# A change to a kernel

A Trainium2 kernel in raw Bass. Each change is traced through the code before it is run; then its result is given, and at the end why.

## The inputs

From the reference program:

~~~python
D_MODEL = 1024
BATCH = 1
SEQ = 256
DEPTH = 1
HEAD_DIM = 64
MOBA_HEADS = 8
MOBA_WIDTH = MOBA_HEADS * HEAD_DIM
MOBA_BLOCK = 256
MOBA_TOPK = 3
MOBA_Q_CHUNK = 16
DIFF_HEADS = 4
DIFF_QK_DIM = HEAD_DIM
DIFF_V_DIM = 2 * HEAD_DIM
DIFF_WIDTH = DIFF_HEADS * DIFF_V_DIM
MIX_WIDTH = MOBA_WIDTH + DIFF_WIDTH
IN_SPLITS = (MOBA_WIDTH, MOBA_WIDTH, MOBA_WIDTH,
             DIFF_HEADS * 2 * DIFF_QK_DIM, DIFF_HEADS * 2 * DIFF_QK_DIM, DIFF_WIDTH)
IN_COLS = sum(IN_SPLITS)
ATTN_Q_BLOCK = 128
ROPE_THETA = 10000.0
EPS = 1e-6
NEG_INF = -1e30
PEER_HEADS = 8
PEER_NKEYS = 128
PEER_EXPERTS = PEER_NKEYS * PEER_NKEYS
PEER_DK = 256
PEER_HALF = PEER_DK // 2
PEER_TOPK = 16
PEER_TOK_CHUNK = 128
MEM_LEN = 256
N_BRANCH = 3
MIX_W = D_MODEL // 2
CONV_K = 3
SB_HEADS = 8
SB_HEAD_DIM = MIX_W // SB_HEADS
SB_BLOCK = 128
RET_HEADS = 4
RET_HEAD_DIM = MIX_W // RET_HEADS
RET_CHUNK = 128
XA_HEADS = 4
XA_HEAD_DIM = D_MODEL // XA_HEADS
D_FF = 4 * D_MODEL
ROPE_BASE = 10000.0
def setup_inputs(seed=0):
    out = dict(first_inputs(seed))
    for name, value in second_inputs(seed + 1).items():
        if name != "x":
            out[name + "_2"] = value
    return out
def setup_inputs(seed=0):
    import zlib
    import numpy as np
    out = dict(_drawn_inputs(seed))
    spreads = {}
    factors = {'attn_norm': 3.49,
     'q_norm_moba': 6.968,
     'k_norm_moba': 8.0,
     'q_norm_diff': 8.0,
     'k_norm_diff': 8.0,
     'lambda_k1': 183.936,
     'lambda_q2': 7.039,
     'lambda_k2': 8.0,
     'moba_out_gain': 7.491,
     'diff_out_gain': 8.0,
     'ffn_norm': 8.0,
     'norm_mix_g_2': 3.257,
     'b_gate_2': 8.0,
     'conv_b_2': 7.764,
     'ret_norm_g_2': 8.0,
     'norm_xa_g_2': 8.0,
     'norm_mem_g_2': 8.0,
     'norm_mlp_g_2': 16.607,
     'final_g_2': 21.632,
     'lambda_q1': 64.0}
    for name, (base, spread) in spreads.items():
        noise = np.random.default_rng([zlib.crc32(name.encode()), seed]).standard_normal(out[name].shape)
        drawn = base * np.exp(spread * noise) if base else spread * noise
        out[name] = __import__('jax').numpy.asarray(drawn.astype(out[name].dtype))
    for name, factor in factors.items():
        out[name] = (out[name] * factor).astype(out[name].dtype)
    return out
~~~

## The kernel

This version passes the check below. Parts that the changes do not touch are left out, as marked.

~~~python
from contextlib import ExitStack
import numpy as np
import concourse.bass as bass
from concourse import mybir
F32 = mybir.dt.float32
F32R = mybir.dt.float32r
U32 = mybir.dt.uint32
ALU = mybir.AluOpType
ACT = mybir.ActivationFunctionType
AX = mybir.AxisListType.X
P = 128
D = 1024
KT = D // P
T = 256
TT = T // P
EPS = 1e-6
NEG = -1e30
LAMBDA_INIT = 0.2
RING = 4
CHUNK = 1024
SC = 384
PEER_H, PEER_K, NKEY = 8, 16, 128
EXPERTS = NKEY * NKEY
UNITS = TT * PEER_H
# ... lines 25 to 39 stand in the diff
N_CHUNKS = 0
for _name, _n in STREAM:
    FIRST[_name] = N_CHUNKS
    N_CHUNKS += _n
C1 = {}
_c = 0
for _name, _n in [("ident", 128), ("iota", 128), ("g_attn", 8), ("g_ffn", 8), ("g_mix", 8), ("g_mem", 8),
                  ("g_xa", 8), ("g_mlp", 8), ("g_heads", 8), ("g_ret", 4), ("conv_w", 12), ("conv_b", 4),
                  ("b_gate", 24)]:
    C1[_name] = (_c, _n)
    _c += _n
N_C1 = _c
C2 = {}
_c = 0
for _name, _n in [("cos", 128), ("sin", 128), ("gains", 384), ("lams", 256), ("mask", SC)]:
    C2[_name] = (_c, _n)
    _c += _n
N_C2 = _c
C3 = {}
_c = 0
for _name, _n in [("cos", 256), ("sin", 256), ("decay", 4 * SC), ("mask", SC), ("tri", 128), ("ones", 128)]:
    C3[_name] = (_c, _n)
# ... lines 62 to 68 stand in the diff
NORMS = ["attn", "mem", "ffn", "mix", "xa", "mlp", "final"]
UNSCALED = ("ffn", "xa", "mlp")
SUMS = {_name: sorted(_parts, key=lambda part: part[1]) if _name in UNSCALED else _parts
        for _name, _parts in HALVES.items()}
def plan():
    order = []
    def add(key, chunk=None):
        order.append((key, chunk))
    def norm(name):
        for g in range(4):
            add((name, "hT", g))
    def natural(name, n_cols, kc, first):
        for n in range(n_cols):
            for t in range(TT):
                early = name in BEFORE.values() and n == n_cols - 1 and t == 0
                add((name, n, t), None if early else first + (n + 1) * kc - 1)
    def transposed(name, n, first):
        for c in range(n):
            add((name, c), first + 2 * c + 1)
    norm("attn")
    natural("w_in", 6, 4, FIRST["w_in"])
    norm("mem")
    for g in range(4):
# ... lines 92 to 100 stand in the diff
        if 3 <= step < 15:
# ... lines 102 to 110 stand in the diff
    norm("ffn")
    for h in range(PEER_H + 1):
        if h < PEER_H:
# ... lines 114 to 125 stand in the diff
    for w in range(2):
        for hp in range(2):
            add(("rT", w, hp))
    for h in range(8):
        add(("z", h))
    transposed("in_conv", 6, FIRST["in_conv"])
    for h in range(4):
        add(("rs", h))
    for c in range(6):
        add(("in_gate", c), FIRST["in_gate"] + 2 * c + 1)
    for h in range(4):
        add(("ro", h))
    for h in range(8):
        add(("cum", h))
    for c in range(6, 12):
        add(("in_gate", c), FIRST["in_gate"] + 2 * c + 1)
# ... lines 142 to 147 left out
    for n in range(3):
        for c in range(2):
            for half in range(2):
                add(("branch", n, c, half), FIRST["branch"] + 4 * n + 2 * c + half)
    natural("w_o", 2, 4, FIRST["w_o"])
    norm("xa")
    transposed("xq", 4, FIRST["xq"])
# ... lines 155 to 161 left out
    natural("xo", 2, 4, FIRST["xo"])
    norm("mlp")
    transposed("mlp_up", 16, FIRST["mlp_up"])
    natural("mlp_down", 2, 16, FIRST["mlp_down"])
    table, results, last = {}, 0, -1
    for n, (key, chunk) in enumerate(order):
        last = chunk if chunk is not None else last
        results += chunk is None
        table[key] = (n, chunk, results, last)
    return table
DVE_CHUNKS = [FIRST["w_in"] + 3, FIRST["w_in"] + 5]
def sums_before(name, t):
    count = sum(len(HALVES.get(m, "tt")) for m in NORMS[:NORMS.index(name)])
    if name not in HALVES:
        return count + t + 1
# ... lines 177 to 188 stand in the diff
        if name in NORMS:
            keys += [(name, "hT", g) for g in range(4)]
        else:
            keys += [(name, g) for g in range(2 if name in ("reT", "sbT") else 4)]
    return {key: i + 1 for i, key in enumerate(keys)}
def build(nc, x_in, mem_in, stream, sub_keys, experts, ffn_rows, c1_in, c2_in, c3_in, fg_in, out):
    at = plan()
    with ExitStack() as ctx:
        sems = {}
        def S(name):
            if name not in sems:
                sems[name] = ctx.enter_context(nc.semaphore(name))
            return sems[name]
        start = -(-nc.sbuf_base // 32) * 32
        place = [0]
        def tensor_at(name, shape, dtype, off):
            return nc.alloc_sbuf_tensor_at(name, [P] + shape, dtype, offset=start + 4 * off)
        def tensor(name, shape, dtype=F32):
            off = place[0]
            place[0] += -(-int(np.prod(shape)) // 8) * 8
            assert start + 4 * place[0] <= nc.sbuf_usable_end
            return tensor_at(name, shape, dtype, off)
        ring = tensor("ring", [RING, CHUNK])
        w_hi = tensor("w_hi", [RING, CHUNK], F32R)
        w_lo = tensor("w_lo", [RING, CHUNK], F32R)
        hT_at = place[0]
        hT_hi = tensor("hT_hi", [KT, T], F32R)
        hT_lo = tensor("hT_lo", [KT, T], F32R)
        xs = tensor("x_res", [TT, D])
# ... lines 218 to 220 left out
        arena_at = place[0]
# ... lines 222 to 229 left out
        slot_loaded = [S(f"slot_loaded{s}") for s in range(RING)]
        bank_evacuated = [S(f"bank_evacuated{b}") for b in range(8)]
        chunk_done, result_done = S("chunk_done"), S("result_done")
        def A(off, n):
            return arena[:, off:off + n]
# ... lines 235 to 250 left out
        hT_1 = [(first_hT[:, 0, k, :], first_hT[:, 1, k, :]) for k in range(KT)]
        hT_of = {m: hT_1 if m == "ffn" else hT for m in NORMS}
        xn = tiles(A(0, 2048))
        proj1 = [tiles(A(2048 + 1024 * g, 1024)) for g in range(6)]
        qn, t1, t2 = A(8192, 1024), A(9216, 1024), A(10240, 1024)
        qkT = [A(11264 + 1024 * g, 1024).rearrange("p (h t) -> p h t", h=4) for g in range(4)]
        c2 = A(15360, N_C2)
        o_c2 = {k: c2[:, o:o + n] for k, (o, n) in C2.items()}
        pm = A(16640, 16 * SC).rearrange("p (m n) -> p m n", m=16)
        sq1 = [A(16640 + 1024 * g, 1024) for g in range(4)]
        pT = A(22784, 12 * SC).rearrange("p (m n) -> p m n", m=12)
        att = tiles(A(27392, 2048))
# ... lines 263 to 269 stand in the diff
        lam = stats(8)
        o_ss, o_rs = stats(24), stats(24)
        ghead = stats(8)
        gain_rows = A(31488, 1024)
        queryT = A(6144, 1024).rearrange("p (h w t) -> p h w t", h=2, w=2)
        subk = A(8192, 2048).rearrange("p (j n) -> p j n", j=16)
        scores = A(10240, 4096).rearrange("p (h t w n) -> p h t w n", h=8, t=TT, w=2)
        top_s = A(14336, 32).rearrange("p (w n) -> p w n", w=2)
        top_u = A(14368, 32).bitcast(U32).rearrange("p (w n) -> p w n", w=2)
        top_f = A(14400, 32).rearrange("p (w n) -> p w n", w=2)
        pos_u = A(14432, 16).bitcast(U32)
# ... lines 281 to 295 left out
        assert len(rows_buf) == GATHERS
# ... lines 297 to 310 left out
        o_c3 = {k: A(a + o - first, n) for k, (o, n) in C3.items()
# ... lines 312 to 330 left out
        def take(eng, key):
            n, chunk, results, _ = at[key]
            if chunk is None:
                eng.wait_ge(result_done, results)
            else:
                eng.wait_ge(chunk_done, chunk + 1)
# ... lines 337 to 342 left out
        def used_by(eng, slot):
            n_tile = PEER_H * PEER_K
            if slot % n_tile == n_tile - 1:
                eng.wait_ge(result_done, at[("y", slot // n_tile, 1)][2])
            else:
                eng.wait_ge(S("slot_used"), slot - slot // n_tile + 1)
# ... lines 349 to 361 left out
        def nat_keys(name):
            if name == "y":
                return [(("y", t, half), t, slice(512 * half, 512 * half + 512))
                        for t in range(TT) for half in range(2)]
            return [((name, n, t), t, slice(512 * n, 512 * n + 512)) for n in range(2) for t in range(TT)]
        ADDED = {"ffn": "w_out", "mix": "y", "xa": "w_o", "mlp": "xo", "final": "mlp_down"}
        seq = {m: i for i, m in enumerate(NORMS)}
        scaled_seq = {m: i for i, m in enumerate(m for m in NORMS if m not in UNSCALED)}
        kv_park = nc.dram_tensor("kv_park", (P, 8, 512), F32).ap()
        block = ctx.enter_context(nc.Block())
        @block.sync
        def _(sp):
            for t in range(TT):
                sp.dma_start(xs[:, t, :], x_in[:, t, :]).then_inc(S(f"x_loaded{t}"), 16)
            for c in range(RING):
# ... lines 377 to 379 left out
            with sp.Fori(1, N_CHUNKS // RING) as it:
                for s in range(RING):
                    sp.wait_ge(S("lo_made"), it * RING + (s - RING + 1))
                    sp.dma_start(ring[:, s, :], stream[it * RING + s]).then_inc(slot_loaded[s], 16)
# ... lines 384 to 388 left out
        def _(pe):
            def weight(c, cols):
                return w_hi[:, c % RING, cols], w_lo[:, c % RING, cols]
# ... lines 392 to 397 left out
            def natural(name, kc, n, lhs, first, ready=None):
                out_t = [open_bank(pe, (name, n, t)) for t in range(TT)]
                def pair(i, t):
                    for kk in range(2):
                        k = 2 * i + kk
                        mm = product(out_t[t][:, :], [part[:, t * P:(t + 1) * P] for part in lhs(k)],
                                     weight(first + n * kc + i, slice(kk * 512, (kk + 1) * 512)),
                                     k == 0, k == 2 * kc - 1)
                    return mm
                tail = RING if at[(name, n, 0)][1] is None else 0
                for i in range(kc - tail):
                    wait_weight(first + n * kc + i)
                    if ready:
                        ready(i)
                    for t in range(TT):
                        mm = pair(i, t)
                    mm.then_inc(chunk_done, 1)
                if tail:
                    for i in range(kc - tail, kc):
                        wait_weight(first + n * kc + i)
                        mm = pair(i, 0)
                    mm.then_inc(result_done, 1)
                    for i in range(kc - tail, kc):
                        pair(i, 1).then_inc(chunk_done, 1)
            def transposed_into(out_, c, ready, rhs):
# ... lines 423 to 426 left out
                mm.then_inc(chunk_done, 1)
            def transposed(name, pair, ready=None, rhs=lambda k: hT[k]):
                bank = open_bank(pe, (name, pair))
                for j in range(2):
                    c = FIRST[name] + 2 * pair + j
                    wait_weight(c)
                    transposed_into(bank[:, j * T:(j + 1) * T], c, ready if j == 0 else None, rhs)
# ... lines 434 to 438 left out
            def norm(name, src):
                four = [open_bank(pe, (name, "hT", g)) for g in range(4)]
                for t in range(TT):
                    if name in UNSCALED:
                        for key, tile, _ in nat_keys(ADDED[name]):
# ... lines 444 to 456 left out
            def h_(k):
# ... lines 458 to 462 left out
            for n in range(6):
                natural("w_in", 4, n, h_, FIRST["w_in"], normed("attn") if n == 0 else None)
            norm("mem", memn)
            for g in range(4):
                pe.wait_ge(S("roped"), g + 1)
                for half in range(2):
                    turn(("qkT", g, half), [proj1[g][:, t, p * P:(p + 1) * P]
                                            for p in (2 * half, 2 * half + 1) for t in range(TT)])
# ... lines 471 to 482 left out
                    pe.wait_ge(S("exps"), u + 1)
                else:
                    pe.wait_ge(S("diffed"), u - 7)
                m = maps_of(u)[0]
                turn(("pT", u), [pm[:, m, i * P:(i + 1) * P] for i in range(3)])
            def attend(key, probs, v, w):
                bank = open_bank(pe, key)
                pe.matmul(bank[:, 0:w], probs[:, 0:P], v[0], start=True, stop=True)
                pe.matmul(bank[:, w:2 * w], probs[:, P:2 * P], v[0], start=True, stop=False)
                pe.matmul(bank[:, w:2 * w], probs[:, 2 * P:SC], v[1], start=False, stop=True)\
                  .then_inc(result_done, 1)
# ... lines 494 to 509 stand in the diff
                if 3 <= step < 15:
                    turn_probs(step - 3)
                if step >= 4:
                    u = step - 4
# ... lines 514 to 520 stand in the diff
            for n in range(2):
                natural("w_out", 4, n, h_1, FIRST["w_out"],
                        (lambda g: wait_evacuated(pe, ("mixT", g))) if n == 0 else None)
            norm("ffn", xs)
            pe.wait_ge(S("subk_loaded"), 16)
            def sub_scores(h):
                wait_evacuated(pe, ("query", h))
                bank = open_bank(pe, ("sub", h))
                for t in range(TT):
                    for w in range(2):
                        i = 2 * t + w
                        mm = pe.matmul(bank[:, i * P:(i + 1) * P], queryT[:, h % 2, w, t * P:(t + 1) * P],
                                       subk[:, 2 * h + w, :], start=True, stop=True)
                mm.then_inc(result_done, 1)
            for h in range(PEER_H + 1):
                if h < PEER_H:
                    transposed("query", h, normed("ffn") if h == 0 else None, h_1)
                if h > 0:
                    sub_scores(h - 1)
            for t in range(TT):
                y_banks = [open_bank(pe, ("y", t, half)) for half in range(2)]
# ... lines 542 to 549 stand in the diff
                                       rows_buf[BUFFER[slot]][:, D + 512 * half:D + 512 * half + 512],
                                       start=(i == 0), stop=(i == n_tile - 1))
                        if i == n_tile - 1:
                            mm.then_inc(result_done, 1)
                    if i < n_tile - 1:
                        mm.then_inc(S("slot_used"), 1)
            norm("mix", xn)
            for n in range(5):
                natural("in_nat", 4, n, h_, FIRST["in_nat"], normed("mix") if n == 0 else None)
            for c in range(4):
                transposed("in_sqk", c)
            for w in range(2):
# ... lines 562 to 620 left out
            for n in range(3):
# ... lines 622 to 624 left out
                for c in range(2):
                    for half in range(2):
                        ch = FIRST["branch"] + 4 * n + 2 * c + half
                        bank = open_bank(pe, ("branch", n, c, half))
# ... lines 629 to 634 left out
                        mm.then_inc(chunk_done, 1)
            for n in range(2):
                natural("w_o", 4, n, h_, FIRST["w_o"], (lambda g: pe.wait_ge(S("merged"), g + 1)) if n == 0 else None)
            norm("xa", xs)
            for c in range(4):
                transposed("xq", c, normed("xa") if c == 0 else None)
# ... lines 641 to 665 left out
            for n in range(2):
                natural("xo", 4, n, h_, FIRST["xo"], (lambda g: wait_evacuated(pe, ("xo_h", g))) if n == 0 else None)
            norm("mlp", xs)
            for c in range(16):
                transposed("mlp_up", c, normed("mlp") if c == 0 else None)
            for n in range(2):
                natural("mlp_down", 16, n, lambda k: (hid_hl[:, 0, k, :], hid_hl[:, 1, k, :]), FIRST["mlp_down"],
                        (lambda i: pe.wait_ge(S("hidden"), i + 1)) if n == 0 else None)
        @block.scalar
        def _(act):
            own = Own(act, "act_own")
            made = [0]
            def hi_parts(last):
                while made[0] <= min(last, N_CHUNKS - 1):
                    c = made[0]
                    act.wait_ge(slot_loaded[c % RING], 16 * (c // RING + 1))
                    if c >= RING:
                        act.wait_ge(chunk_done, c - RING + 1)
                    nc.scalar.activation(w_hi[:, c % RING, :], ring[:, c % RING, :], ACT.Copy)\
                      .then_inc(S("hi_made"), 1)
                    made[0] += 1
            def hi_before(key):
                last = at[key][3]
                hi_parts(last + RING - 1 if last >= 0 else 1)
            def copy_out(key, dst, scale=1.0, n=512, last=True, src=None):
                hi_before(key)
                bank = take(act, key)
                ins = nc.scalar.activation(dst, bank[:, 0:n] if src is None else src(bank), ACT.Copy, scale=scale)
                if last:
                    ins.then_inc(evac_sem(key), 1)
# ... lines 696 to 702 left out
            def sumsq(name, src, junk, of=range(TT)):
# ... lines 704 to 710 left out
                last = LAST[BEFORE[name]]
                hi_parts(last - 1)
                for i, (n, t) in enumerate(SUMS[name]):
                    if t not in of:
                        continue
                    hi_parts(last - 1 if n == 0 and name != "mix" else last if t == 0 else last + RING - 1)
# ... lines 717 to 722 left out
            def sub_out(h):
                hi_before(("sub", h))
                act.wait_ge(S("rstd"), 2 * seq["ffn"] + TT)
                bank = take(act, ("sub", h))
                for t in range(TT):
                    ins = nc.scalar.activation(scores[:, h, t, :, :], bank[:, 256 * t:256 * t + 256], ACT.Copy,
                                               scale=rstd["ffn"][:, t:t + 1])
# ... lines 730 to 738 left out
            for n in range(6):
                for t in range(TT):
                    hi_before(("w_in", n, t))
                    bank = take(act, ("w_in", n, t))
# ... lines 743 to 745 left out
                    else:
                        copy_out(("w_in", n, t), proj1[n][:, t, :])
# ... lines 748 to 751 left out
                    act.wait_ge(S("mem_loaded"), 16)
                    sumsq("mem", mem, memn)
            norm_out("mem", con("g_mem"))
            for g in range(4):
                for half in range(2):
                    copy_out(("qkT", g, half), qkT[g][:, 2 * half:2 * half + 2, :])
            def exps(m):
                act.wait_ge(S("maxes"), m + 1)
                nc.scalar.activation(pm[:, m, 0:P], pm[:, m, 0:P], ACT.Exp, bias=nmax[:, 2 * m:2 * m + 1],
                                     accum_out=psums[:, 2 * m:2 * m + 1])
                nc.scalar.activation(pm[:, m, P:SC], pm[:, m, P:SC], ACT.Exp, bias=nmax[:, 2 * m + 1:2 * m + 2],
                                     accum_out=psums[:, 2 * m + 1:2 * m + 2]).then_inc(S("exps"), 1)
# ... lines 764 to 796 stand in the diff
            norm_out("ffn", con("g_ffn"))
            sumsq("ffn", xs, xn, (1,))
            for h in range(PEER_H + 1):
                if h < PEER_H:
                    if h >= 2:
                        wait_evacuated(act, ("sub", h - 2))
                    copy_out(("query", h), queryT[:, h % 2, :, :])
                if h > 0:
                    sub_out(h - 1)
            hi_parts(LAST["query"] + RING)
            def gate_exps(u):
# ... lines 808 to 811 left out
            def weigh(slot, count=BATCH):
                act.wait_ge(S("dots"), slot + count)
                g = gelus[:, slot % 16:slot % 16 + count]
                own.link(nc.scalar.activation(g, dots[:, slot:slot + count], ACT.Gelu))
                act.wait_ge(S("gates_ready"), slot // PEER_K + 1)
                for i in range(slot, slot + count):
                    own.mark(nc.scalar.activation(w_slot[:, i % 16:i % 16 + 1], gelus[:, i % 16:i % 16 + 1],
                                                  ACT.Copy, scale=gates[:, i:i + 1]))
                own.sync()
                for i in range(slot, slot + count):
                    if i >= DIAGS:
                        used_by(act, i - DIAGS)
                    nc.scalar.activation(diag[:, i % DIAGS, :], ident, ACT.Copy,
                                         scale=w_slot[:, i % 16:i % 16 + 1]).then_inc(S("diag_made"), 1)
            for u in range(UNITS):
                if u == 0:
                    for first in range(2):
# ... lines 829 to 837 stand in the diff
                        for i, count in LAST_BATCHES:
                            weigh(i, count)
                    if b == 2 and u + 2 < UNITS:
                        gate_exps(u + 2)
# ... lines 842 to 848 stand in the diff
            for n in range(5):
                for t in range(TT):
                    copy_out(("in_nat", n, t), nat2[n][:, t, :])
            for c in range(4):
                copy_out(("in_sqk", c), sqkT[:, c // 2, 2 * (c % 2):2 * (c % 2) + 2, :])
            for w in range(2):
                for hp in range(2):
                    copy_out(("rT", w, hp), rT[w][:, 2 * hp:2 * hp + 2, :])
            for q in range(2):
                hi_parts(LAST["in_sqk"] + RING + 2 * q)
                act.wait_ge(S("abs_ready"), q + 1)
# ... lines 860 to 862 left out
            for c in range(6):
                copy_out(("in_conv", c), cv[:, c // 2, 2 * (c % 2):2 * (c % 2) + 2, :])
# ... lines 865 to 876 left out
            for h in range(4):
                copy_out(("ro", h), o_ret[:, :, h * P:(h + 1) * P], n=2 * P,
# ... lines 879 to 884 left out
            for q in range(2):
                copy_out(("so", q), o_stick[:, :, 256 * q:256 * q + 256].rearrange("p t (h d) -> p t h d", h=4),
# ... lines 887 to 894 left out
            act.dma_start(A(8192, 4096), kv_park.rearrange("p i n -> p (i n)")).then_inc(S("kv_loaded"), 16)
            sumsq("xa", xs, xn2, (0,))
            norm_out("xa", con("g_xa"))
            sumsq("xa", xs, xn2, (1,))
            for c in range(4):
                copy_out(("xq", c), xqT[:, 2 * c:2 * c + 2, :])
# ... lines 901 to 909 left out
            for h in range(5):
                if h < 4:
                    copy_out(("xpT", h), xpT[:, h, :, :])
# ... lines 913 to 915 left out
            sumsq("mlp", xs, xn2, (0,))
            norm_out("mlp", con("g_mlp"))
            sumsq("mlp", xs, xn2, (1,))
# ... lines 919 to 927 left out
            sumsq("final", xs, xn2)
        @block.gpsimd
        def _(pool):
# ... lines 931 to 935 left out
            def norm_tile(name, t):
                pool.wait_ge(S("sumsq"), sums_before(name, t))
                dst, first = rstd[name][:, t:t + 1], ss[name][:, 0, t:t + 1]
                if name in HALVES:
                    own.link(nc.gpsimd.tensor_scalar(first, first, 1.0 / D, EPS, ALU.mult, ALU.add))
                    own.link(nc.gpsimd.tensor_scalar(dst, ss[name][:, 1, t:t + 1], 1.0 / D, first, ALU.mult, ALU.add))
                else:
                    own.link(nc.gpsimd.tensor_scalar(dst, first, 1.0 / D, EPS, ALU.mult, ALU.add))
                nc.gpsimd.tensor_tensor(dst, dst, minus_half[:, 0:1], ALU.pow).then_inc(S("rstd"), 1)
            def norm(name):
                if name in BEFORE:
                    lo_parts(LAST[BEFORE[name]] + (RING if name in UNSCALED else 0))
                norm_tile(name, 0)
                if name in BEFORE:
                    lo_parts(LAST[BEFORE[name]] + RING - 2)
                norm_tile(name, 1)
            made = [0]
            def lo_part(slot, c):
                pool.wait_ge(S("hi_made"), c + 1)
                nc.gpsimd.tensor_tensor(w_lo[:, slot, :], ring[:, slot, :], w_hi[:, slot, :].bitcast(F32),
                                        ALU.subtract).then_inc(S("lo_made"), 1)
            def lo_parts(last):
                last = min(last, N_CHUNKS - 1)
                while made[0] <= last:
                    loops = (last + 1 - made[0]) // RING
                    if made[0] % RING == 0 and loops > 1 and made[0] > max(DVE_CHUNKS):
                        with pool.Fori(made[0] // RING, made[0] // RING + loops) as it:
                            for s in range(RING):
                                lo_part(s, it * RING + s)
                        made[0] += RING * loops
                    elif made[0] in DVE_CHUNKS:
                        pool.wait_ge(S("lo_by_dve"), DVE_CHUNKS.index(made[0]) + 1)
                        i = DVE_CHUNKS.index(made[0])
                        nc.gpsimd.memset(lo_mark[:, i:i + 1], 0.0).then_inc(S("lo_made"), 1)
                        made[0] += 1
                    else:
                        lo_part(made[0] % RING, made[0])
                        made[0] += 1
            own.link(nc.gpsimd.memset(minus_half, -0.5))
            norm("attn")
            for g in range(4):
                lo_parts(FIRST["w_in"] + 4 * (g + 1) - 1 + RING + 1)
                pool.wait_ge(S("head_sums"), g + 1)
# ... lines 979 to 985 stand in the diff
            norm("ffn")
            lo_parts(FIRST["query"] + FIRST_LO - 1)
            def gather(slot):
                u, b = slot // PEER_K, BUFFER[slot]
                pool.wait_ge(S("experts_ready"), u + 1)
# ... lines 991 to 997 stand in the diff
                    out=rows_buf[b], out_offset=None, in_=experts,
                    in_offset=bass.IndirectOffsetOnAxis(ap=expert_u[:, slot:slot + 1], axis=0))\
                  .then_inc(S(f"rows_landed{b}"), 16)
# ... lines 1001 to 1008 stand in the diff
            norm_tile("mix", 1)
            lo_parts(FIRST["in_gate"] + 11 + RING + 4)
            pool.wait_ge(S("ret_sums"), 1)
            rsqrt(r_rs, r_ss, 1.0 / 128, S("ret_rstd"))
            for name in ("xa", "mlp", "final"):
                norm(name)
        @block.vector
        def _(dve):
            own = Own(dve, "dve_own")
            v = nc.vector
            def split_lo(key, dsts, gains=None):
# ... lines 1020 to 1040 left out
            def add(key, t, cols):
                bank = take(dve, key)
                if key[0] == "mlp_down":
                    v.scalar_tensor_tensor(xs[:, t, cols], bank[:, :], hidden_scale[:, t:t + 1], xs[:, t, cols],
                                           ALU.mult, ALU.add).then_inc(evac_sem(key), 1)
                    return
                v.tensor_tensor(xs[:, t, cols], xs[:, t, cols], bank[:, :], ALU.add).then_inc(evac_sem(key), 1)
            def add_and_scale(name, finish):
                keys = {(cols.start // 512, t): (key, t, cols) for key, t, cols in nat_keys(ADDED[name])}
                for i, part in enumerate(HALVES[name]):
                    add(*keys[part])
                    if finish and all(p in HALVES[name][:i + 1] for p in ((0, part[1]), (1, part[1]))):
                        for n in range(2):
                            wait_evacuated(dve, keys[n, part[1]][0])
# ... lines 1055 to 1057 left out
            def low_part(c):
                dve.wait_ge(S("hi_made"), c + 1)
                v.tensor_tensor(w_lo[:, c % RING, :], ring[:, c % RING, :], w_hi[:, c % RING, :].bitcast(F32),
# ... lines 1061 to 1087 left out
            for g in range(4):
# ... lines 1089 to 1094 left out
                for t in range(TT):
                    bank = take(dve, ("w_in", g, t))
# ... lines 1097 to 1105 left out
                    v.tensor_tensor(o2[:, :, :, 32:64], qt[:, :, :, 0:32],
                                    sg[:, :, 32:64].unsqueeze(1).to_broadcast([P, nh, w, 32]), ALU.mult)\
                     .then_inc(evac_sem(("w_in", g, t)), 1)
                for t in range(TT):
                    wait_evacuated(dve, ("w_in", g, t))
# ... lines 1111 to 1178 left out
            add_and_scale("ffn", None)
            norm_low("ffn", con("g_ffn"))
            dve.wait_ge(S("gain_loaded"), 16)
            for t in range(TT):
                dve.wait_ge(S("rstd"), 2 * seq["ffn"] + t + 1)
                own.mark(v.scalar_tensor_tensor(xn[:, t, :], xs[:, t, :], rstd["ffn"][:, t:t + 1], gain_rows,
# ... lines 1185 to 1230 left out
            def dot(slot):
                b = BUFFER[slot]
                dve.wait_ge(S(f"rows_landed{b}"), 16 * USES[slot])
                v.tensor_tensor_reduce(out=rows_buf[b][:, 0:D], in0=xn[:, slot // (PEER_H * PEER_K), :], in1=rows_buf[b][:, 0:D],
                                       scale=1.0, scalar=0.0, op0=ALU.mult, op1=ALU.add,
                                       accum_out=dots[:, slot:slot + 1]).then_inc(S("dots"), 1)
            mix = {(cols.start // 512, t): (key, t, cols) for key, t, cols in nat_keys("y")}
            def mix_add(t):
                for n in range(2):
                    add(*mix[n, t])
            def mix_scale(t):
                for n in range(2):
                    wait_evacuated(dve, mix[n, t][0])
                scaled("mix", t, xs, xn)
# ... lines 1245 to 1248 left out
            for u in range(UNITS):
                for k in range(PEER_K):
                    if k == PEER_K // 2 and u + 2 < UNITS:
                        select(u + 2)
                    if k == PEER_K // 2 and u == PEER_H:
                        mix_add(0)
                    dot(u * PEER_K + k)
# ... lines 1256 to 1261 left out
            norm_low("mix", con("g_mix"))
# ... lines 1263 to 1346 left out
            for n in range(3):
                for c in range(2):
                    for half in range(2):
                        key = ("branch", n, c, half)
                        k = 4 * c + 2 * half
# ... lines 1352 to 1358 left out
                        else:
                            wait_evacuated(dve, ("in_gate", (n * KT + k) // 2))
                            wait_evacuated(dve, ("branch", n - 1, c, half))
# ... lines 1362 to 1370 left out
            add_and_scale("xa", None)
            norm_low("xa", con("g_xa"))
            dve.wait_ge(S("rstd"), 2 * seq["xa"] + TT)
            own.link(v.tensor_scalar(score_scale, rstd["xa"], 1.0 / 16, None, ALU.mult))
# ... lines 1375 to 1387 left out
            add_and_scale("mlp", None)
            norm_low("mlp", con("g_mlp"))
# ... lines 1390 to 1395 left out
            dve.wait_ge(S("rstd"), 2 * seq["mlp"] + TT)
            own.link(v.tensor_tensor(hidden_scale, rstd["mlp"], rstd["mlp"], ALU.mult))
            def to_output(t):
                dve.wait_ge(S("rstd"), 2 * seq["final"] + t + 1)
                dve.wait_ge(S("fg_loaded"), 16)
                v.scalar_tensor_tensor(y_out[:, t, :], xs[:, t, :], rstd["final"][:, t:t + 1], fgain,
                                       ALU.mult, ALU.mult).then_inc(S("y_ready"), 1)
            add_and_scale("final", to_output)
def natural_chunks(w):
    k, n = w.shape
    w = w.reshape(k // 256, 2, P, n // 512, 512)
    return w.transpose(3, 0, 2, 1, 4).reshape(-1, P, CHUNK)
# ... lines 1408 to 1439 left out
def kernel(**inputs):
    import concourse.bacc as bacc
    from concourse.bass_utils import run_bass_kernel_spmd
    a = {k: np.asarray(v) for k, v in inputs.items()}
    f = np.float32
    w_in, w_in_2 = a["w_in"][0], a["w_in_2"][0]
    h = 512
    cut = [w_in[:, h * i:h * i + h] for i in (0, 1, 3, 4, 2, 5)]
    seg = [w_in_2[:, h * i:h * i + h] for i in range(10)]
    cb, cc, ch, sq, sk, sv, rq, rk, rv, rg = seg
    parts = {
        "w_in": natural_chunks(np.concatenate(cut, 1)),
        "w_out": natural_chunks(a["w_out"][0]),
        "query": transposed_chunks(a["peer_query"][0]),
        "in_nat": natural_chunks(np.concatenate([rq, rk, sv, rv, rg], 1)),
        "in_sqk": transposed_chunks(np.concatenate([sq, sk], 1)),
        "in_conv": transposed_chunks(np.concatenate([cb, cc, ch], 1)),
        "in_gate": transposed_chunks(w_in_2[:, 10 * h:]),
# ... lines 1458 to 1465 stand in the diff
        "mlp_down": natural_chunks(a["w_down_2"][0]),
    }
    for name, n in STREAM:
        assert parts[name].shape == (n, P, CHUNK), (name, parts[name].shape)
    mask, smask, decay, tri = shape_constants()
    c1 = np.concatenate([
        np.eye(P, dtype=f), rows(np.arange(P, dtype=f)), columns(a["attn_norm"]), columns(a["ffn_norm"]),
        columns(a["norm_mix_g_2"]), columns(a["norm_mem_g_2"]), columns(a["norm_xa_g_2"]),
        columns(a["norm_mlp_g_2"]), columns(a["moba_out_gain"]), columns(a["diff_out_gain"]),
        columns(a["ret_norm_g_2"]), columns(a["conv_w_2"]), columns(a["conv_b_2"]), columns(a["b_gate_2"])], 1)
    cos, sin = rotary_tables(64)
# ... lines 1477 to 1481 left out
    arrays = {
        "x": tokens(a["x"][0]).reshape(P, TT, D), "mem": tokens(a["mem_2"][0]).reshape(P, TT, D),
        "stream": np.concatenate([parts[name] for name, _ in STREAM]),
# ... lines 1485 to 1488 left out
    arrays = {k: np.ascontiguousarray(v) for k, v in arrays.items()}
    nc = bacc.Bacc("TRN2", target_bir_lowering=False, num_devices=1)
    args = [nc.dram_tensor("in_" + k, v.shape, mybir.dt.from_np(v.dtype), kind="ExternalInput").ap()
            for k, v in arrays.items()]
    out = nc.dram_tensor("out", (TT, P, D), F32, kind="ExternalOutput").ap()
    build(nc, *args, out)
    r = run_bass_kernel_spmd(nc, [{"in_" + k: v for k, v in arrays.items()}], core_ids=[0])
    return r.results[0]["out"].reshape(1, T, D)
~~~

## The check

Each version is built for the chip and then run in the instruction-level simulator with its race detector on. The run must end, and the outputs must be finite and agree with the reference within bounds. A version can fail by a data race, a semaphore race, a deadlock, NaN or inf, wrong values, a read of memory that it has not written, or a refusal by the build. The simulator fills memory that was never written with NaN and refuses most reads of bytes that still belong to an earlier tile.

## Change 1, to the kernel above

~~~diff
--- before.py
+++ after.py
@@ -25,15 +25,17 @@
 SLOTS = UNITS * PEER_K
 BATCH = 4
 GATHERS = 13
-VALUES_AT = 32
+MEMORY_AT = {32: ("xk", 0), 48: ("xk", 1), 64: ("xk", 2), 80: ("xk", 3), 112: ("xv", 0), 152: ("xv", 1)}
+MEMORY_OUT = {slot + 12: piece for slot, piece in MEMORY_AT.items()}
+LOW_AT = {60: 6, 76: 8, 104: 12, 140: 16, 184: 20}
 DIAGS = 8
 LAST_BATCHES = [(SLOTS - 4, 2), (SLOTS - 2, 1), (SLOTS - 1, 1)]
 FIRST_LO = 10
 FIRST_GATHERS = 8
-BUFFER = [s % 11 if s < 55 else (s - 44) % GATHERS for s in range(SLOTS)]
+BUFFER = [s % 11 if s < 187 else (s - 176) % GATHERS for s in range(SLOTS)]
 USES = [BUFFER[:s + 1].count(BUFFER[s]) for s in range(SLOTS)]
 EARLIER = [max((i for i in range(s) if BUFFER[i] == BUFFER[s]), default=None) for s in range(SLOTS)]
-STREAM = [("w_in", 24), ("xk", 8), ("xv0", 4), ("w_out", 8), ("query", 16), ("xv1", 4),
+STREAM = [("w_in", 24), ("w_out", 8), ("query", 16), ("xk", 8), ("xv", 8),
           ("in_nat", 20), ("in_sqk", 8), ("in_conv", 12), ("in_gate", 24), ("branch", 12), ("w_o", 8),
           ("xq", 8), ("xo", 8), ("mlp_up", 32), ("mlp_down", 32)]
 FIRST = {}
@@ -62,7 +64,7 @@
     _c += _n
 N_C3 = _c
 LAST = {_name: FIRST[_name] + _n - 1 for _name, _n in STREAM}
-BEFORE = {"ffn": "w_out", "mix": "xv1", "xa": "w_o", "mlp": "xo", "final": "mlp_down"}
+BEFORE = {"ffn": "w_out", "mix": "xv", "xa": "w_o", "mlp": "xo", "final": "mlp_down"}
 HALVES = {"mix": [(0, 0), (1, 0), (0, 1), (1, 1)]}
 for _name in ("ffn", "xa", "mlp", "final"):
     HALVES[_name] = [(0, 0), (0, 1), (1, 0), (1, 1)]
@@ -92,9 +94,6 @@
         for half in range(2):
             add(("qkT", g, half))
     for step in range(12 + 4):
-        for keys, _, _ in memory_work(step):
-            for key, chunk in keys:
-                add(key, chunk)
         if step < 12:
             for m in maps_of(step):
                 add(("score", m))
@@ -102,9 +101,6 @@
             add(("pT", step - 3))
         if step >= 4:
             add(("pv", step - 4))
-    for keys, _, _ in memory_work(16):
-        for key, chunk in keys:
-            add(key, chunk)
     for g in range(4):
         add(("mixT", g))
     natural("w_out", 2, 4, FIRST["w_out"])
@@ -114,12 +110,13 @@
             add(("query", h), FIRST["query"] + 2 * h + 1)
         if h > 0:
             add(("sub", h - 1))
-    for half in range(2):
-        add(("y", 0, half))
-    for key, chunk in values(1):
-        add(key, chunk)
-    for half in range(2):
-        add(("y", 1, half))
+    for slot in range(SLOTS):
+        if slot in MEMORY_AT:
+            for key, chunk in memory_keys(*MEMORY_AT[slot]):
+                add(key, chunk)
+        if slot % (SLOTS // TT) == 0:
+            for half in range(2):
+                add(("y", slot // (SLOTS // TT), half))
     norm("mix")
     natural("in_nat", 5, 4, FIRST["in_nat"])
     transposed("in_sqk", 4, FIRST["in_sqk"])
@@ -177,12 +174,10 @@
     return count + 1 + max(i for i, (_, tile) in enumerate(SUMS[name]) if tile == t)
 def maps_of(unit):
     return [unit] if unit < 8 else [8 + 2 * (unit - 8), 9 + 2 * (unit - 8)]
-MEMORY_STEPS = {("xk", 0): 2, ("xk", 1): 5, ("xk", 2): 8, ("xk", 3): 12, ("xv", 0): 16}
-def values(n):
-    return [(("xv", n, t), LAST[f"xv{n}"]) for t in range(TT)]
-def memory_work(step):
-    return [([((name, n), FIRST[name] + 2 * n + 1)] if name == "xk" else values(n), name, n)
-            for (name, n), at_step in MEMORY_STEPS.items() if at_step == step]
+def memory_keys(name, n):
+    if name == "xk":
+        return [((name, n), FIRST[name] + 2 * n + 1)]
+    return [((name, n, t), FIRST[name] + 4 * n + 3) for t in range(TT)]
 def split_order():
     keys = []
     for name in ("attn", "mem", "mixT", "ffn", "mix", "reT", "sbT", "xa", "xo_h", "mlp"):
@@ -263,7 +258,7 @@
         cosg = [A(29440 + 256 * g, 256) for g in range(4)]
         sing = [A(30464 + 256 * g, 256) for g in range(4)]
         mem, memn = tiles(A(22784, 2048)), tiles(A(24832, 2048))
-        stage = [A(8192 + 512 * i, 512) for i in range(6)] + [A(7168 + 512 * i, 512) for i in range(2)]
+        stage = [A(7168 + 512 * i, 512) for i in range(2)]
         hd_ss = [stats(16) for _ in range(4)]
         hd_rs = [stats(16) for _ in range(4)]
         nmax, psums, prec = stats(32), stats(32), stats(32)
@@ -494,16 +489,14 @@
             for t in range(TT):
                 wait_evacuated(pe, ("w_in", 4, t))
                 wait_evacuated(pe, ("w_in", 5, t))
-            def memory(step):
-                for _, name, n in memory_work(step):
-                    if name == "xk":
-                        transposed(name, n)
-                    else:
-                        natural(name, 4, n, h_, FIRST[f"xv{n}"] - 4 * n)
+            def memory(name, n):
+                if name == "xk":
+                    transposed(name, n)
+                else:
+                    natural(name, 4, n, h_, FIRST[name])
             for g in range(4):
                 normed("mem")(g)
             for step in range(16):
-                memory(step)
                 if step < 12:
                     for m in maps_of(step):
                         score(m)
@@ -514,7 +507,6 @@
                     g, w, h = (4, 64, u) if u < 8 else (5, 128, u - 8)
                     wait_evacuated(pe, ("pT", u))
                     attend(("pv", u), pT[:, u, :], [proj1[g][:, t, h * w:(h + 1) * w] for t in range(TT)], w)
-            memory(16)
             pe.wait_ge(S("att_normed"), 1)
             for g in range(4):
                 turn(("mixT", g), [att[:, t, k * P:(k + 1) * P] for k in (2 * g, 2 * g + 1) for t in range(TT)])
@@ -542,8 +534,8 @@
                 n_tile = PEER_H * PEER_K
                 for i in range(n_tile):
                     slot = t * n_tile + i
-                    if slot == VALUES_AT:
-                        natural("xv", 4, 1, h_, FIRST["xv1"] - 4)
+                    if slot in MEMORY_AT:
+                        memory(*MEMORY_AT[slot])
                     pe.wait_ge(S("diag_made"), slot + 1)
                     for half in range(2):
                         mm = pe.matmul(y_banks[half][:, :], diag[:, slot % DIAGS, :],
@@ -764,33 +756,30 @@
             def park(keys, name, n):
                 for i, (key, _) in enumerate(keys):
                     piece = n if name == "xk" else 4 + 2 * i + n
-                    place = stage[n if name == "xk" else 4 + 2 * n + i]
-                    copy_out(key, place)
+                    side = (n if name == "xk" else i) % 2
+                    if parked[side]:
+                        act.wait_ge(S(f"kv_parked{side}"), 16 * parked[side])
+                    copy_out(key, stage[side])
                     wait_evacuated(act, key)
-                    act.dma_start(kv_park[:, piece, :], place).then_inc(S("kv_parked"), 16)
-            def memory_out(step):
-                for keys, name, n in memory_work(step):
-                    park(keys, name, n)
+                    act.dma_start(kv_park[:, piece, :], stage[side]).then_inc(S(f"kv_parked{side}"), 16)
+                    parked[side] += 1
+            parked = [0, 0]
             act.wait_ge(S("roped"), 4)
             for step in range(13):
                 if step < 12:
                     for m in maps_of(step):
                         exps(m)
-                memory_out(step + 2)
                 if step >= 1:
                     u = step - 1
                     copy_out(("pT", u), pT[:, u, :], n=SC)
-            memory_out(15)
-            hi_parts(LAST["xv0"])
             for u in range(4, 12):
                 wait_evacuated(act, ("pv", u))
             nc.scalar.activation(xn, att, ACT.Square).then_inc(S("att_squares"), 1)
-            memory_out(16)
+            hi_parts(FIRST["w_out"] + RING - 1)
             act.wait_ge(S("head_gain"), 1)
             for g in range(4):
                 ks = (2 * g, 2 * g + 1)
                 split_hi(("mixT", g), [hT_1[k] for k in ks], [ghead[:, k:k + 1] for k in ks])
-            act.wait_ge(S("kv_parked"), 16 * 6)
             act.dma_start(subk, sub_keys).then_inc(S("subk_loaded"), 16)
             act.dma_start(gain_rows, ffn_rows).then_inc(S("gain_loaded"), 16)
             sumsq("ffn", xs, xn, (0,))
@@ -829,9 +818,10 @@
                         gate_exps(first)
                 for b in range(PEER_K // BATCH):
                     slot = u * PEER_K + b * BATCH
-                    if slot == VALUES_AT + 4 * BATCH:
-                        park(values(1), "xv", 1)
-                        hi_parts(LAST["xv1"] + RING)
+                    if slot in MEMORY_OUT:
+                        name, n = MEMORY_OUT[slot]
+                        park(memory_keys(name, n), name, n)
+                        hi_parts(memory_keys(name, n)[0][1] + RING)
                     if slot < SLOTS - BATCH:
                         weigh(slot)
                     else:
@@ -842,7 +832,8 @@
                     if u == PEER_H and b == 3:
                         sumsq("mix", xs, xn, (0,))
             sumsq("mix", xs, xn, (1,))
-            act.wait_ge(S("kv_parked"), 16 * 8)
+            for side in range(2):
+                act.wait_ge(S(f"kv_parked{side}"), 16 * 4)
             for a, first, w in c3_parts:
                 act.dma_start(A(a, w), c3_in[:, first:first + w]).then_inc(S("c3_loaded"), 16)
             norm_out("mix", con("g_mix"))
@@ -979,7 +970,7 @@
                 rsqrt(hd_rs[g], hd_ss[g], 1.0 / 64, S("head_rstd"))
             lo_parts(LAST["w_in"])
             norm("mem")
-            lo_parts(LAST["xv0"])
+            lo_parts(FIRST["w_out"] + RING - 1)
             pool.wait_ge(S("att_sums"), 2)
             rsqrt(o_rs[:, 0:16], o_ss[:, 0:16], 1.0 / 64, S("att_rstd"))
             rsqrt(o_rs[:, 16:24], o_ss[:, 16:24], 1.0 / 128, S("att_rstd"))
@@ -991,7 +982,7 @@
                 if EARLIER[slot] is not None:
                     used_by(pool, EARLIER[slot])
                 elif b >= 11:
-                    pool.wait_ge(chunk_done, LAST["xv1"] + 1)
+                    pool.wait_ge(chunk_done, LAST["xv"] + 1)
                 elif b >= 8:
                     wait_evacuated(pool, ("sub", PEER_H - 1))
                 nc.gpsimd.indirect_dma_start(
@@ -1001,8 +992,8 @@
             for slot in range(SLOTS):
                 if slot == FIRST_GATHERS:
                     lo_parts(LAST["query"] + RING)
-                if slot == VALUES_AT + 3 * PEER_K:
-                    lo_parts(LAST["xv1"] + RING)
+                if slot in LOW_AT:
+                    lo_parts(FIRST["xk"] + LOW_AT[slot] - 1)
                 if slot == (PEER_H + 2) * PEER_K:
                     norm_tile("mix", 0)
                 gather(slot)
@@ -1458,8 +1449,7 @@
         "branch": np.concatenate([transposed_chunks(w) for w in a["w_branch_2"][0]]),
         "w_o": natural_chunks(a["w_o_2"][0]),
         "xk": transposed_chunks(a["w_xkv_2"][0][:, :D]),
-        "xv0": natural_chunks(a["w_xkv_2"][0][:, D:D + 512]),
-        "xv1": natural_chunks(a["w_xkv_2"][0][:, D + 512:]),
+        "xv": natural_chunks(a["w_xkv_2"][0][:, D:]),
         "xq": transposed_chunks(a["w_xq_2"][0]),
         "xo": natural_chunks(a["w_xo_2"][0]),
         "mlp_up": transposed_chunks(a["w_up_2"][0]),
~~~

### Trace

1. Hunks in order.
 - Constants: MEMORY_AT, MEMORY_OUT, LOW_AT; BUFFER keeps 11 buffers up to slot 186; STREAM is reordered.
 - BEFORE["mix"] becomes "xv". plan() drops the memory keys from attention and puts them among the slots. memory_keys replaces values/memory_work.
 - stage shrinks to two pieces, A(7168) and A(7680).
 - PE: memory products run at slots 32, 48, 64, 80, 112, 152.
 - ACT: park uses the semaphores kv_parked0/1; hi_parts(27) comes before mixT; the wait before the subk load goes; MEMORY_OUT; the final waits.
 - Pool: lo_parts(27); gather waits for LAST["xv"]; LOW_AT. Host: one "xv" array.

2. Chunk numbers: w_in 0-23, w_out 24-31, query 32-47, xk 48-55, xv 56-63, in_nat from 64. The total before in_nat was 24+8+4+8+16+4 = 64, so everything from in_nat on keeps its number. natural_chunks puts the column block outermost, so xv block n is 56+4n..59+4n. PE reads `first + n * kc + i` with first = 56, and memory_keys gives 59 and 63. These agree.

3. "xv" is now in BEFORE.values(). Does natural take its tail branch? `tail = RING if at[(name, n, 0)][1] is None else 0`. The keys come from memory_keys with chunk 59 or 63, so tail is 0, with one chunk_done per chunk. ACT's take waits for chunk_done 60 or 64. The result_done numbering counts only y keys here, in PE order.

4. Attention phase. ACT's hi_before with last = 23 makes high parts up to 26. Pool then runs lo_parts(27), which needs hi 27. ACT makes hi 27 at `hi_parts(FIRST["w_out"] + RING - 1)`, after att_squares and before the head_gain wait. Hi 27 needs chunk_done 24 (w_in complete) and load 27, which needs 24 low parts, all made by lo_parts(LAST["w_in"]). Pool therefore reaches the att_sums wait and no cycle forms.
 w_out block 0 uses 24-27, all present. sumsq("ffn") makes up to 30, then 31 (chunk_done 28). Pool's norm("ffn") asks lo_parts(35) from made = 28, so Fori(7, 9). Lo 28-31 serve the tail. Hi 32-34 come from the ffn hi_before(31+3) and hi 35 from the query hi_before(33+3). Hi 35 needs chunk_done 32, which the tail's second pass gives. This closes.

5. Peer weights. Start: ACT hi 51 (chunk_done 48), Pool lo 51 at slot 8.
 - PE slot 32: chunks 48, 49 ready. ACT slot 44: hi 52, take at chunk_done 50, hi 53 (needs lo 49).
 - PE slot 48: 50, 51 ready. Pool slot 60: lo 53 waits for ACT's slot 44, which needs dots up to 43 only. ACT slot 60: hi 54, then 55 (chunk_done 52, lo 51).
 - PE slot 64: 52, 53 from Pool slot 60. Pool 76: lo 55. ACT 76: hi 56, 57, needing lo 53.
 - PE 80: 54, 55. ACT 92: hi 58, 59, needing lo 55. Pool 104: lo 59.
 - PE 112: 56-59. ACT 124: hi up to 62 (chunk_done 59), then 63. Pool 140: lo 63. PE 152: 60-63. ACT 164: hi 67. Pool 184: lo 67.
 Every Pool wait refers to an ACT slot at least 12 back. PE at 152 needs Pool only at 140, whose previous gather, 139, needs slot 128 used. No cycle.

6. Does ACT reach each MEMORY_OUT? The loop visits multiples of 4, and 44, 60, 76, 92, 124, 164 all qualify. Diag 43 already needs slot 35 used, so PE is past 32. sumsq("mix", (0,)) at slot 140 asks hi 62 and 63, both made at 124, so it does not wait on the later xv 1.

7. PSUM banks. open_bank is left out; eight bank_evacuated semaphores suggest plan position modulo 8. Call y(0,0) position n0. Then y0 is n0, n0+1; xk 0-3 is n0+2..5; xv 0 is n0+6, n0+7; y1 is n0+8, n0+9; xv 1 is n0+10, n0+11. y0 stays open while six other keys come, which fills exactly eight banks and reuses none. y1 waits for y0's evacuation, xv 1 for xk 0 and xk 1, parked at 44 and 60. In attention keys only disappear, so each key's predecessor by eight is older.

8. The stall at slot 128: PE waits for mix_add(0), which DVE issues before dot(136). Dots 128-135 need gathers 128-135, and with 11 buffers those need slots 117-124 used. PE has finished 127. ACT diag 135 needs 127 used, through result_done of y(0,1). This closes even with the smaller pool of buffers.

9. Buffers. BUFFER[186] = 10, 187 → 11, 188 → 12, 189 → 0, whose earlier user is 176. Buffers 11 and 12 first appear at 187 and 188 with EARLIER None, and Pool waits for chunk_done 64, after the last read of mem's hT at slot 152. Buffers 0-10 were all filled by slot 10 while hT was still to be read at slot 32, and the ffn and mixT splits use hT_1. Mem's hT is therefore undisturbed by any printed line, and `normed("mem")` for four groups still stands before attention.

10. Staging. Sides: xk 0, 2 and each xv's t = 0 use side 0, the others side 1, four each. Before each reuse ACT waits `16 * parked[side]`, so one DMA at most is in flight per semaphore. The Trainium skill's DMA page says only the full count means landed, and warns about two DMAs in flight sharing a semaphore; that does not arise. wait_evacuated(act, key) orders the copy before the DMA. The final waits ask 64 on each side, matching four DMAs, before c3 and the later kv_park read. Pieces n and 4+2t+n stay 0-7, each written once.

11. Memory under stage: words 7168-8191 are proj1[5], read last by pv, whose evacuation ACT waits for. queryT ends at 7168 and subk begins at 8192. The removed kv_parked wait before subk guarded stage at 8192-10239. Those words now hold only qn and t1, whose users precede the `roped` wait of 4. Other tenants of 7168-8191 in omitted lines cannot be read, but the same two stage pieces were used from slot 48 on already.

12. Forecast. No fault found. The riskiest access is the gather into buffers 11 and 12 over mem's hT, closed by `pool.wait_ge(chunk_done, LAST["xv"] + 1)` together with the boundary 187. The riskiest wait chain, high and low parts against the ring, closes at each slot in step 5. The version should pass.

Verdict before the run: it passes the check (chance of passing: 88 in 100).

### Result

The version passed the check. It also gave the right result on a Trainium2 chip.

## Why change 1 passed

A near version failed with a semaphore race:

~~~text
SemaphoreRace: Activation (I-6941) waits for semaphore $155 kv_parked >= 16, which can be met by Activation (I-6785) (incremented it to 16) and also by Activation (I-6865) (incremented it to 32): on hardware the wait may pass after either.
~~~

From that version to this one:

~~~diff
--- before.py
+++ after.py
@@ -757,12 +757,12 @@
                 for i, (key, _) in enumerate(keys):
                     piece = n if name == "xk" else 4 + 2 * i + n
-                    place = stage[(n if name == "xk" else i) % 2]
-                    if parked[0] >= 2:
-                        act.wait_ge(S("kv_parked"), 16 * (parked[0] - 1))
-                    copy_out(key, place)
+                    side = (n if name == "xk" else i) % 2
+                    if parked[side]:
+                        act.wait_ge(S(f"kv_parked{side}"), 16 * parked[side])
+                    copy_out(key, stage[side])
                     wait_evacuated(act, key)
-                    act.dma_start(kv_park[:, piece, :], place).then_inc(S("kv_parked"), 16)
-                    parked[0] += 1
-            parked = [0]
+                    act.dma_start(kv_park[:, piece, :], stage[side]).then_inc(S(f"kv_parked{side}"), 16)
+                    parked[side] += 1
+            parked = [0, 0]
             act.wait_ge(S("roped"), 4)
             for step in range(13):
@@ -833,5 +833,6 @@
                         sumsq("mix", xs, xn, (0,))
             sumsq("mix", xs, xn, (1,))
-            act.wait_ge(S("kv_parked"), 16 * 8)
+            for side in range(2):
+                act.wait_ge(S(f"kv_parked{side}"), 16 * 4)
             for a, first, w in c3_parts:
                 act.dma_start(A(a, w), c3_in[:, first:first + w]).then_inc(S("c3_loaded"), 16)
~~~

The tight place is the reuse of two staging pieces for eight parked results. Each side now has its own semaphore, and `act.wait_ge(S(f"kv_parked{side}"), 16 * parked[side])` waits for every earlier DMA of that side before `copy_out` overwrites the piece. One DMA at most is in flight per semaphore. Each side gets four DMAs, so the final waits for `16 * 4` cover all eight.

The near version put both sides on `kv_parked` and waited for `16 * (parked[0] - 1)`. At the third park that is 16, while the first two DMAs may both be in flight. The message says this: the wait for 16 can be met by I-6785 (to 16) or by I-6865 (to 32). The rule is in the message and in the Trainium skill's DMA page: engine completions of two DMAs sharing a semaphore can fill one count, so it does not show which has landed. The near version on a chip: not run.

The weights also keep moving. Each Pool wait in `LOW_AT` (slots 60, 76, 104, 140, 184) needs high parts that ACT makes at slots 44, 60, 92, 124 and 164, so Pool waits only on earlier slots. Buffers 11 and 12 are first gathered at slots 187 and 188, behind `pool.wait_ge(chunk_done, LAST["xv"] + 1)`.

The trace in hindsight. The forecast was right. Step 10 decided it: it counted four DMAs per side, found one in flight per semaphore, and named the very hazard that the near version's message reports. Step 5's chunk and slot numbers recount correctly, and the run confirms that the chain ends.

Step 7 assumed that `open_bank` takes plan position modulo 8, which is not printed. Step 9 and the last step took from the wait, not from the left-out `rows_buf` lines, that buffers 11 and 12 lie over mem's `hT`. Step 11 left open who else uses words 7168 to 8191 in the omitted lines. The pass in the simulator with its race detector on shows no conflict in that run for these three; the chip run adds only a right result.

To carry over. When a change makes DMA stores recycle a few staging pieces, count the DMAs that can be in flight on each semaphore at each reuse wait; a wait for an intermediate count is sound only if each increment that it does not count is ordered after the wait or after the increments that it counts.
